# A change to a kernel

A Trainium2 kernel in raw Bass. Each change is traced through the code before it is run; then its result is given, and at the end why.

## The inputs

From the reference program:

~~~python
D_MODEL = 1024
BATCH = 1
SEQ = 1024
DEPTH = 1
DEC_BATCH = 8
DEC_SEQ = 8
PAST_LEN = 2048
PAGE_SIZE = 128
D_ATTN = D_MODEL // 2
D_CONV = D_MODEL - D_ATTN
HEAD_DIM = 64
N_HEADS = D_ATTN // HEAD_DIM
N_KV_HEADS = 2
KV_DIM = N_KV_HEADS * HEAD_DIM
WINDOW = 128
BLOCK = 128
CONV_WIDTH = 31
CONV_GROUPS = 8
MEM_LEN = 256
MEM_HEADS = 4
MEM_HEAD_DIM = D_MODEL // MEM_HEADS
N_GROUPS = 4
EXPERTS_PER_GROUP = 8
N_EXPERTS = N_GROUPS * EXPERTS_PER_GROUP
TOP_K = 2
D_EXPERT = D_MODEL // 4
D_IN = D_ATTN + 2 * KV_DIM + 2 * D_CONV
EPS = 1e-6
NEG_INF = -1e30
kernel_name = 'hymba_swa_conformer_hmoe_step'
~~~

The reference program's inputs, by name, type and shape:

~~~text
x_prompt: float32 [1, 1024, 1024]
x_sample: float32 [8, 8, 1024]
cache_swa_k: float32 [1, 8, 128, 2, 64]
cache_swa_v: float32 [1, 8, 128, 2, 64]
state_conv: float32 [1, 8, 30, 512]
cache_mem_k: float32 [1, 8, 256, 4, 256]
cache_mem_v: float32 [1, 8, 256, 4, 256]
mem_prompt: float32 [1, 256, 1024]
norm_mix_g: float32 [1, 1024]
w_in: float32 [1, 1024, 1792]
q_norm_g: float32 [1, 64]
k_norm_g: float32 [1, 64]
attn_sinks: float32 [1, 8]
conv_dw_w: float32 [1, 31, 512]
conv_dw_b: float32 [1, 512]
conv_ln_g: float32 [1, 512]
conv_ln_b: float32 [1, 512]
w_out: float32 [1, 1024, 1024]
norm_xa_g: float32 [1, 1024]
norm_mem_g: float32 [1, 1024]
w_mq: float32 [1, 1024, 1024]
w_mk: float32 [1, 1024, 1024]
w_mv: float32 [1, 1024, 1024]
mq_norm_g: float32 [1, 256]
mk_norm_g: float32 [1, 256]
w_mo: float32 [1, 1024, 1024]
norm_ffn_g: float32 [1, 1024]
w_router_group: float32 [1, 1024, 4]
b_router_group: float32 [1, 4]
w_router_expert: float32 [1, 1024, 32]
b_router_expert: float32 [1, 32]
w_exp_gate: float32 [1, 32, 1024, 256]
w_exp_up: float32 [1, 32, 1024, 256]
w_exp_down: float32 [1, 32, 256, 1024]
~~~

## The kernel

This version passes the check below. Parts that the changes do not touch are left out, as marked.

~~~python
import numpy as np
import concourse.bass as bass
from concourse import mybir
from contextlib import ExitStack
D = 1024
DC = D // 128
SEQ, DEC_B, DEC_T = 1024, 8, 8
NS = DEC_B * DEC_T
NTOK = SEQ + NS
HEADS, HD, KVH = 8, 64, 2
CONV, TAPS = 512, 31
CC = CONV // 128
# ... lines 13 to 15 left out
NG, EPG = 4, 8
NE, FE = 32, 256
NT = 9
PART = 32
NR = 24
OVER = 28
NSLOT = NR + OVER
NB = NR
EVEN = (NB + 1) // 2
POS = 256
# ... lines 26 to 36 left out
COLUMNS = [((3, 4, 0, 2), (2, 5, 0, 2)), ((2, 6, 0, 2), (3, 6, 0, 2)), ((1, 7, 0, 2), (3, 2, 0, 2)), ((3, 5, 0, 2), (0, 0, 0, 2)),
# ... lines 38 to 42 left out
BLOCKS = [0, 20, 1, 21, 22, 15, 11, 16, 2, 7, 3, 13, 14, 12, 23, 8, 4, 9, 19, 17, 18, 5, 10, 6]
FIRST = [rank_of(*b[0][0:2]) for b in COLUMNS]
SECOND = [rank_of(*b[1][0:2]) for b in COLUMNS if len(b) == 2]
FAR = [rank_of(0, 0), rank_of(0, 1)]
# ... lines 47 to 52 stand in the diff
          ("iota", POS), ("tri33", 33), ("tok", NT), ("thr", 8), ("o16", OVER)]
CAT = {}
# ... lines 55 to 72 left out
    rows = []
# ... lines 74 to 90 left out
    put("sel", np.tile(np.array(FIRST + SECOND + FAR, np.float32)[None, :], (128, 1)))
# ... lines 92 to 94 left out
def rows_of(s):
    return NS if s == 0 else 128
def weight_plan():
    need, uses = [], {}
    for n, at in enumerate(BLOCKS):
# ... lines 100 to 103 left out
    def place(w, u):
        slot[w] = u
        count[u] += 1
        landed[w] = count[u]
# ... lines 108 to 118 left out
def build(nc, i, o):
# ... lines 120 to 123 left out
    X = mybir.AxisListType.X
    ctx = ExitStack()
    with ctx:
        def sb(name, cols, dt=f32, rows=128):
# ... lines 128 to 130 left out
        W = sb("W", 38912)
        RIN, ROUT, RMQ, RMO = 0, 14336, 22528, 30720
        G = sb("G", 12800)
        cst = sb("cst", 256)
        ident, meanw = cst[:, 0:128], cst[:, 128:256]
# ... lines 136 to 140 left out
        br_bc = sb("br_bc", 36)
        dwT = sb("dwT", CC * TAPS)
        LG = sb("LG", NT * 36)
        WR = sb("WR", DC * 36)
        gate_1 = sb("gate_1", 1)
        idxs = sb("idxs", 4, i32)
        samp_i = sb("samp_i", NSLOT, i32)
        idx_i = sb("idx_i", NSLOT, i32)
# ... lines 149 to 153 left out
        def view(base, off, *dims):
            n = int(np.prod(dims))
            v = base[:, off:off + n]
            if len(dims) == 2:
                return v.rearrange("p (a b) -> p a b", a=dims[0])
            if len(dims) == 3:
                return v.rearrange("p (a b c) -> p a b c", a=dims[0], b=dims[1])
            if len(dims) == 4:
                return v.rearrange("p (a b c d) -> p a b c d", a=dims[0], b=dims[1], c=dims[2])
            return v
# ... lines 164 to 183 left out
        S = view(W, RMO, HEADS, 256)
# ... lines 185 to 214 left out
        Z3 = view(W, ROUT + 3072, D)
        H3 = view(W, ROUT + 4096, DC, 128)
# ... lines 217 to 228 left out
        def rc(name):
            lo = CAT[name][0] - CAT["tri"][0]
            return RC[:, lo:lo + CAT[name][1] - CAT[name][0]]
        tri, sel, caps, ones, iota, tri33, tok, thr, o16 = (rc(n) for n in ("tri", "sel", "caps", "ones", "iota", "tri33", "tok", "thr", "o16"))
# ... lines 233 to 239 left out
        RO, RP3, RM, RR, RQ, TABLE = tt(2, NE), tt(2, NE), tt(NE), tt(2, POS), tt(2, 2, NE), view(G, 12288, POS)
        T_EXP, T_GATE, T_FLAG, T_SAMP, T_TOK = tt(NG), tt(3), tt(NR), tt(NR), tt(NR)
        CNT, KEY, GCNT, GRANK, RANK, PERM, PSEL, OWN = tt(NE), tt(NE), tt(NG), tt(NG), tt(NE), tt(NE), tt(NSEL + 2), tt(1)
# ... lines 243 to 245 left out
        RA = view(W, ROUT + 8136, NE)
# ... lines 247 to 252 left out
        R_ROOM = view(G, 9216 - 128, 128)
        R_RANK, R_EXP, R_BASE, R_FL, R_ROW, R_GATE = (rt(2 * NT) for _ in range(6))
        RE2, RG8, RE3, R_EID = rt(2 * NT, NE), rt(2 * NT, 8), rt(OVER, NE), rt(OVER)
        R_TOK, R_FLAG, R_CAP = rt(OVER), rt(OVER), rt(NE)
# ... lines 257 to 262 stand in the diff
        WGU.append(view(W, RMQ, 2, 8192)[:, :, 6144:8192].rearrange("p g (c f) -> p g c f", c=DC))
        WGU.append(view(G, 4096, 2, DC, FE))
        WD = [view(W, a, 2, D) for _, a in SLOT] + [view(W, 12288, 2, D), view(G, 2048, 2, D)]
# ... lines 266 to 271 left out
        B = [ctx.enter_context(nc.psum_tensor(f"bank{k}", [128, 512], f32)) for k in range(8)]
# ... lines 273 to 289 left out
        M = {n: sem(n) for n in """c_in memg_in small_in bc_in win_in wout_in wmq_in wmo_in dist_in wr_in skv_in rconst_in
# ... lines 291 to 303 left out
        AFTER, ALIAS = {}, {}
        for name, (first, count) in {
# ... lines 306 to 349 left out
            "rt_done": ("ln2_done", NT),
            "lg_ready": ("ln3_done", NT),
            "h3_ready": ("ub_sig", NT),
            "r_hot": ("mk_normed", 4),
            "r_rank": ("mkt_done", 4),
            "r_rows": ("mkn_ready", 2),
# ... lines 356 to 361 stand in the diff
            "eid_ready": ("c_in", 16),
            "r_tt": ("skv_in", 80),
            "r_place": ("win_in", 64),
# ... lines 365 to 384 left out
        def bc(ap, n, axis):
            if axis == 2:
                return ap[:, :, None].to_broadcast([ap.shape[0], ap.shape[1], n])
            return ap[:, None, :].to_broadcast([ap.shape[0], n, ap.shape[1]])
# ... lines 389 to 415 left out
        def _(sp):
# ... lines 417 to 443 left out
            wr = view(WR, 0, DC, 36)
# ... lines 445 to 589 left out
        def _(pool):
# ... lines 591 to 643 left out
            def add_block(n):
                at = BLOCKS[n]
                pool.wait_ge(M["yb_readyA"], n + 1)
                pool.wait_ge(M["yb_readyD"], n + 1)
# ... lines 648 to 656 stand in the diff
                    pool.wait_ge(M["zt4_done"], 2 * n + 2)
                    at = BLOCKS[n + 2]
                    gather(idx_i[:, at:at + 1], zg_in[n % 2], ZG[n % 2])
                if n == 3:
                    pool.wait_ge(M["gate_ready"], 1)
# ... lines 662 to 669 left out
            with pool.If(total > 1):
                for n in range(NB - YBUFS, NB):
                    wait_add(pool, n)
                with pool.Fori(1, OVER + 1) as n:
                    pool.tensor_copy(idxs[:, 0:1], idx_i[:, bass.ds(n + (NR - 1), 1)])
                    pool.tensor_copy(idxs[:, 1:2], samp_i[:, bass.ds(n + (NR - 1), 1)])
                    pool.tensor_copy(gate_1[:, :], gate_s[:, bass.ds(n + (NR - 1), 1)]).then_inc(M["idx_copied"], 1)
# ... lines 677 to 688 left out
        def _(pe):
            pe.wait_ge(M["c_in"], 16)
            pe.wait_ge(M["memg_in"], 16)
            pe.transpose(B[6][:, 0:8], STAGE[0:8, :], ident[0:8, 0:8]).then_inc(M["vec_tdone"], 1)
# ... lines 693 to 719 left out
            def ln_variance(s3):
                n3 = rows_of(s3)
# ... lines 722 to 737 left out
            def ln_spread(s3):
                n3 = rows_of(s3)
# ... lines 740 to 782 left out
            for it in range(NT + 2):
# ... lines 784 to 797 left out
                if 0 <= s2 < NT:
# ... lines 799 to 819 left out
                    if s2 == 0:
                        for b in range(DEC_B):
                            rows, at = slice(32 * (b % 4), 32 * (b % 4) + 32), 256 * (b // 4)
                            for kv in range(KVH):
                                part = slice(64 * kv, 64 * kv + 64)
# ... lines 825 to 829 left out
                    else:
                        for j in range(4):
                            for kt in ([0] if s2 >= 2 else []) + [1]:
                                for kv in range(KVH):
                                    part = slice(64 * kv, 64 * kv + 64)
# ... lines 835 to 838 left out
                if 0 <= s3:
                    n3 = rows_of(s3)
# ... lines 841 to 903 left out
                if 0 <= s2 < NT:
# ... lines 905 to 912 left out
                    for k, kt in enumerate(kts):
# ... lines 914 to 917 left out
                        bank = B[2 if s2 == NT - 1 else 4] if k else B[0]
# ... lines 919 to 946 left out
                if 0 <= s2 < NT:
# ... lines 948 to 950 left out
                    if s2 == 0:
                        for part, kv in halves:
                            pe.matmul(B[6][part, 0:4 * NS], VV[0][0:n2, part], pt[0:n2, 1, kv, :], start=True, stop=False, skip_group_check=True)
                        for b in range(DEC_B):
                            cols = slice(32 * b, 32 * b + 32)
# ... lines 956 to 965 left out
            def turn_memory(b):
                pe.wait_ge(mk_in[b % 2], 16 * (b // 2 + 1))
                for mt in range(2):
                    for half, (got, done) in enumerate((("mkbA_ready", "mkb_tA"), ("mkbD_ready", "mkb_tD"))):
                        if b > 2:
                            pe.wait_ge(M[got], AFTER[got] + 2 * (b - 2) + mt - 1)
                        elif mt == 0:
                            pe.wait_ge(M["mk0_ready"], 8)
                        bank = B[(4 if mt == 0 else 0) + half]
                        for c in range(4):
                            k = 4 * half + c
                            mm = pe.transpose(bank[:, c * 128:(c + 1) * 128], MKB[b % 2][:, mt, k * 128:(k + 1) * 128], ident)
# ... lines 978 to 1013 stand in the diff
                if s1 < NT:
# ... lines 1015 to 1018 left out
                    if s1 >= 3:
                        pe.wait_ge(M["h3_ready"], AFTER["h3_ready"] + 2 * (s1 - 2))
                        pe.wait_ge(M["lg_ready"], AFTER["lg_ready"] + s1 - 2)
# ... lines 1022 to 1068 left out
                if 0 <= s2 < NT:
                    pe.wait_ge(M["p2_ready"], AFTER["p2_ready"] + s2 + 1)
                    if s1 >= 3:
                        pe.wait_ge(M["h3_ready"], AFTER["h3_ready"] + 2 * (s1 - 2))
                        pe.wait_ge(M["lg_ready"], AFTER["lg_ready"] + s1 - 2)
# ... lines 1074 to 1109 left out
                if s4 >= 0 and s3 != NT - 1:
                    route_table(s4)
                if 0 <= s3 < NT:
                    n3 = rows_of(s3)
                    pe.wait_ge(M["z3_ready"], AFTER["z3_ready"] + s3 + 1)
# ... lines 1115 to 1126 stand in the diff
                    if s2 == 0:
                        pe.wait_ge(M["wmo_in"], 64)
# ... lines 1129 to 1131 left out
                        for mm in product_pair(lambda c: OT2[:, c, 0:NS], DC, lambda c: [(B[2 + half], w_mo[:, c, 512 * half:512 * half + 512]) for half in range(2)]):
                            mm.then_inc(M["mo_done"], 1)
# ... lines 1134 to 1149 stand in the diff
            place(B[3], 0)
            pe.wait_ge(M["r_tot"], 1)
# ... lines 1152 to 1158 stand in the diff
                    for c in range(4):
                        k = 4 * half + c
                        mm = pe.transpose(B[half][:, c * 128:(c + 1) * 128], ZG[u][:, k * 128:(k + 1) * 128], ident)
                    yield mm
            def tiles_of(n):
                slots = [WSLOT[rank_of(*chunk[0:2])] for chunk in COLUMNS[BLOCKS[n]] for _ in range(chunk[3])]
# ... lines 1165 to 1180 left out
            def expert_step(n):
# ... lines 1182 to 1199 left out
                if n == 2:
                    pe.wait_ge(M["r_ov"], 1)
                    pe.matmul(B[5][:, 320:353], ROV[0:32, :], tri33[0:32, :], start=True, stop=True)
                    pe.matmul(B[5][:, 353:353 + NE], R_ROOM[0:32, :], ident[0:NE, 0:NE], start=True, stop=True).then_inc(M["r_base"], 1)
# ... lines 1204 to 1210 left out
                    pe.wait_ge(M["yb_readyA"], n)
                    pe.wait_ge(M["yb_readyD"], n)
# ... lines 1213 to 1219 stand in the diff
            weights_of(0, wgu_in, 32, [0] * SLOTS)
            gate_up(tiles_of(0), 0).then_inc(M["gu_done"], 1)
# ... lines 1222 to 1246 left out
        def _(act):
            act.wait_ge(M["vec_tdone"], 1)
            act.activation(cvec[:, 0:8], B[6][:, 0:8], ACT.Copy).then_inc(M["vec_ready"], 1)
# ... lines 1250 to 1253 left out
            for m in range(2):
# ... lines 1255 to 1259 left out
                if m == 0:
                    act.wait_ge(M["vec_tdone"], 2)
                    act.activation(cvec[:, 8:NV], B[6][:, 8:NV], ACT.Copy).then_inc(M["vec_ready"], 1)
                    act.activation(view(dwT, 0, CC, TAPS), B[6][:, 64:192].rearrange("p (c t) -> p c t", c=CC)[:, :, 0:TAPS], ACT.Copy).then_inc(M["vec_ready"], 1)
# ... lines 1264 to 1266 left out
                for half in range(2):
                    act.wait_ge(M["mv_done"], 2 * m + half + 1)
                    act.activation(MV[:, m, 512 * half:512 * half + 512], B[4 + half][:, :], ACT.Copy).then_inc(M["mv_ready"], 1)
                act.wait_ge(M["mkt_done"], 2 * m + 1)
                act.activation(MKT[:, 0:4, m * 128:(m + 1) * 128], B[6][:, :].rearrange("p (c t) -> p c t", c=4), ACT.Copy).then_inc(M["mktA_ready"], 1)
# ... lines 1272 to 1280 left out
            def build_diagonals(t0, t1):
                for t in range(t0, t1):
                    for c in range(CC):
                        at = c * TAPS + DVE_TAPS + t
                        act.activation(DIAG[:, t, c, :], ident, ACT.Copy, scale=dwT[:, at:at + 1]).then_inc(M["diag_ready"], 1)
# ... lines 1286 to 1304 left out
            for it in range(NT + 2):
# ... lines 1306 to 1343 left out
                if 0 <= s3:
                    n3 = rows_of(s3)
# ... lines 1346 to 1372 left out
                if s1 < NT:
# ... lines 1374 to 1380 left out
                    if s1 == 0:
                        for half in range(2):
                            act.wait_ge(M["skt_done"], half + 1)
                            act.activation(SKT[:, 4 * half:4 * half + 4, :], B[6 + half][:, :].rearrange("p (b t) -> p b t", b=4), ACT.Copy).then_inc(M["skt_ready"], 1)
# ... lines 1385 to 1392 left out
                if 0 <= s2 < NT:
# ... lines 1394 to 1396 left out
                    for k, kt in enumerate(kts):
# ... lines 1398 to 1401 left out
                        if s2 == 0:
                            act.activation(pt[0:nk, kt, 0, :], B[4 * k][0:nk, 0:256], ACT.Copy).then_inc(M["ptA_ready"], 1)
                        else:
                            bank = B[2 if s2 == NT - 1 else 4] if k else B[0]
                            act.activation(pt[:, kt, 0:4, :], bank[:, :].rearrange("p (h t) -> p h t", h=4), ACT.Copy).then_inc(M["ptA_ready"], 1)
                    if len(kts) == 2:
                        act.wait_ge(M["ptD_done"], seen + 2)
                        if s2 == 0:
                            act.activation(pt[0:n2, 1, 1, :], B[6][0:n2, 0:256], ACT.Copy).then_inc(M["ptA_ready"], 1)
                        else:
                            act.activation(pt[:, 1, 4:8, :], B[6][:, :].rearrange("p (h t) -> p h t", h=4), ACT.Copy).then_inc(M["ptA_ready"], 1)
# ... lines 1413 to 1433 left out
                if 0 <= s2 < NT:
                    act.wait_ge(M["pvA_done"], s2 + 1)
                    act.wait_ge(M["pvD_done"], s2 + 1)
                    if s2 >= 1:
                        act.wait_ge(M["wo_done"], 2 * s2)
                        act.activation(OT, B[6][:, :].rearrange("p (j t) -> p j t", j=4), ACT.Copy).then_inc(M["otA_ready"], 1)
                    else:
                        act.activation(OT[:, :, 0:NS].rearrange("p j (b t) -> p b j t", t=DEC_T),
                                       B[6][:, 0:4 * NS].rearrange("p (b j t) -> p b j t", b=DEC_B, j=4), ACT.Copy).then_inc(M["otA_ready"], 1)
                if it == NT + 1:
                    act.wait_ge(x1_in[1], 16)
                    act.wait_ge(M["ptD_done"], 2 * NT - 1)
# ... lines 1446 to 1452 stand in the diff
                s1, s2, s3, s4 = it, it - 1, it - 2, it - 3
                if 0 <= s4:
                    gate_exp(s4)
                if 0 <= s3 < NT:
                    n3 = rows_of(s3)
                    act.wait_ge(M["x2_ready"], AFTER["x2_ready"] + 2 * s3 + 2)
                    act.activation(SQ2[0:n3, :], XB(s3)[0:n3, :], ACT.Square, accum_out=st[0:n3, 40:41]).then_inc(M["z3_sq"], 1)
                if s2 == 0:
                    for b in range(2, DEC_B):
                        for mt in range(2):
                            act.wait_ge(M["mkb_tA"], AFTER["mkb_tA"] + 2 * b + mt + 1)
                            act.wait_ge(M["mkb_used"], b - 1)
                            act.activation(MKTB[b % 2][:, 0:4, mt * 128:(mt + 1) * 128], B[4 if mt == 0 else 0][:, :].rearrange("p (c t) -> p c t", c=4), ACT.Copy).then_inc(M["mkbA_ready"], 1)
                if 0 <= s2 < NT:
# ... lines 1467 to 1480 left out
                    if s2 == 0:
# ... lines 1482 to 1488 left out
                        act.activation(dst, src, ACT.Copy).then_inc(M["ot2A_ready"], 1)
                    else:
                        act.activation(PT2[:, 0, :, 0:n2], B[0][:, :].rearrange("p (h t) -> p h t", h=4)[:, :, 0:n2], ACT.Copy).then_inc(M["pt2A_ready"], 1)
                        act.wait_ge(M["pv2A_done"], AFTER["pv2A_done"] + s2)
                        act.wait_ge(M["mo_done"], AFTER["mo_done"] + 2 * s2)
                        act.activation(OT2[:, 0:4, 0:n2], B[6][:, :].rearrange("p (c t) -> p c t", c=4)[:, :, 0:n2], ACT.Copy).then_inc(M["ot2A_ready"], 1)
                if 1 <= s1 < NT:
                    n1 = rows_of(s1)
                    act.wait_ge(M["zt_done"], 2 * (s1 + NT + 3))
# ... lines 1498 to 1503 stand in the diff
                    if s3 >= 0:
# ... lines 1505 to 1508 left out
            def expert_step(n):
# ... lines 1510 to 1513 left out
                act.activation(AT[p], B[4 + p][:, 0:256].rearrange("p (c t) -> p c t", c=2), ACT.Copy).then_inc(M["at_ready"], 1)
# ... lines 1515 to 1517 left out
                act.activation(YB[n % YBUFS][:, 0:512], B[6][:, :], ACT.Copy).then_inc(M["yb_readyA"], 1)
# ... lines 1519 to 1522 left out
            with act.If(total > 1):
                with act.Fori(1, OVER + 1) as n:
# ... lines 1525 to 1527 left out
                    act.activation(AT[0], B[4][:, 0:256].rearrange("p (c t) -> p c t", c=2), ACT.Copy).then_inc(M["over_atr"], 1)
                    act.wait_ge(added[0], n * 32 + (ADDS0 - 32))
                    act.wait_ge(M["over_dn"], AFTER["over_dn"] + n * 2 - 1)
                    act.activation(YB[0][:, 0:512], B[6][:, :], ACT.Copy).then_inc(M["over_yA"], 1)
        @block.vector
        def _(dve):
            steps = [0]
            def link(ins):
                steps[0] += 1
                ins.then_inc(M["dve"], 1)
                dve.wait_ge(M["dve"], steps[0])
# ... lines 1539 to 1558 left out
            for m in range(2):
# ... lines 1560 to 1566 left out
                dve.tensor_reduce(st[:, 4:8], Z.rearrange("p (h d) -> p h d", h=MH), X, ALU.add).then_inc(M["mk_ssq"], 1)
# ... lines 1568 to 1604 left out
            def add_x1(s):
                n, xr = rows_of(s), XR[(s + 2) % 4]
                for half in range(2):
                    dve.wait_ge(M["wo_done"], 2 * s + half + 1)
                    cols = slice(512 * half, 512 * half + 512)
                    dve.tensor_tensor(xr[0:n, cols], B[half][held(s, half), :], xr[0:n, cols], ALU.add).then_inc(M["x1_ready"], 1)
            CUTS = [28, 40, 60, 68, 84, 116]
            for it in range(NT + 2):
# ... lines 1613 to 1663 left out
                if 0 <= s3:
                    n3 = rows_of(s3)
# ... lines 1666 to 1724 left out
                if s1 < NT:
# ... lines 1726 to 1745 left out
                    dve.tensor_tensor(kdst, kdst, bc(gk_bc[0:n1, :], KVH, 1), ALU.mult).then_inc(M["kn_ready"], 1)
                if s1 == NT:
                    dve.wait_ge(M["q2_sq"], AFTER["q2_sq"] + 2)
                    dve.tensor_reduce(st[0:NS, 32:36], Z[0:NS, :].rearrange("p (h d) -> p h d", h=MH), X, ALU.add).then_inc(M["q2_ssq"], 1)
# ... lines 1750 to 1752 left out
                    for half in range(2):
                        dve.tensor_tensor(QN2_S[0:NS, 2 * half:2 * half + 2, :], B[4 + half][held(0, half), :].rearrange("p (h d) -> p h d", h=2),
                                          bc(st[0:NS, 36 + 2 * half:38 + 2 * half], MHD, 2), ALU.mult).then_inc(M["q2n_ready"], 1)
# ... lines 1756 to 1770 left out
            def route_hot(s3):
                n = rows_of(s3)
                lg, top, key, sel = LG[0:n, 36 * s3:36 * s3 + 36], T_TOP[0:n, :], T_KEY[0:n, :], T_SEL[0:n, :]
                og = T_OG[0:n, :]
                def first_max(oh, x, best, w):
                    link(dve.tensor_reduce(best, x, X, ALU.max))
                    link(dve.scalar_tensor_tensor(key[:, 0:w], x, best, down8[0:n, 8 - w:8], ALU.is_equal, ALU.mult))
                    link(dve.tensor_reduce(top[:, 3:4], key[:, 0:w], X, ALU.max))
                    link(dve.tensor_scalar(oh, key[:, 0:w], top[:, 3:4], None, ALU.is_equal))
                if s3 == 0:
                    dve.wait_ge(M["rconst_in"], 16)
# ... lines 1782 to 1817 stand in the diff
                elif s4 == SORT_TILE:
                    a.then_inc(M["r_part"], 1)
# ... lines 1820 to 1825 stand in the diff
                near, far = bank[:, 320:320 + NSEL], bank[:, 320 + NSEL:322 + NSEL]
                second = near[:, NR:NSEL]
                link(dve.tensor_copy(dst[:, 0:NR], near[:, 0:NR]))
                lo, hi = LATE_FIRST[0], LATE_FIRST[-1] + 1
                dve.tensor_copy(dst[0:64, lo:hi], near[64:128, lo:hi])
                dve.tensor_copy(dst[0:96, FAR_FIRST:FAR_FIRST + 1], far[0:96, 0:1])
                lo, hi = HALVES[0], HALVES[-1] + 1
                link(dve.tensor_copy(dst[64:128, lo:hi], second[0:64, lo:hi]))
                for q in range(4):
                    lo, hi = QUARTER[q][0], QUARTER[q][-1] + 1
                    dve.tensor_copy(dst[96:128, lo:hi], second[32 * q:32 * q + 32, lo:hi])
                lo = QUARTER[4][0]
                return dve.tensor_copy(dst[96:128, lo:lo + 1], far[0:32, 1:2])
            def route_sort():
                link(dve.tensor_reduce(GCNT, CNT.rearrange("p (g e) -> p g e", g=NG), X, ALU.add))
                link(dve.scalar_tensor_tensor(GCNT, iota[:, 0:NG], -1.0 / 8, GCNT, ALU.mult, ALU.add))
                link(dve.scalar_tensor_tensor(KEY, iota[:, 0:NE], -1.0 / 64, CNT, ALU.mult, ALU.add))
                link(dve.tensor_tensor(GCMP, bc(GCNT, NG, 1), bc(GCNT, NG, 2), ALU.is_gt))
                link(dve.tensor_reduce(GRANK, GCMP, X, ALU.add))
                keys = KEY.rearrange("p (g e) -> p g e", g=NG)
                link(dve.tensor_tensor(ABOVE, keys[:, :, None, :].to_broadcast([128, NG, EPG, EPG]), keys[:, :, :, None].to_broadcast([128, NG, EPG, EPG]), ALU.is_gt))
# ... lines 1847 to 1856 stand in the diff
            def samples(dst, flag, src):
                link(dve.tensor_scalar(flag, src, float(SEQ), 2.0 * PAD_TOK, ALU.is_lt, ALU.mult))
                link(dve.scalar_tensor_tensor(dst, src, float(-SEQ), flag, ALU.add, ALU.add))
# ... lines 1860 to 1881 stand in the diff
                if s1 < NT:
                    n1 = rows_of(s1)
# ... lines 1884 to 1900 left out
                if 0 <= s3 < NT:
                    n3 = rows_of(s3)
# ... lines 1903 to 1906 left out
                    dve.tensor_scalar(by_row(Z3[0:n3, :], DC), XB(s3)[0:n3, :].rearrange("p (f c) -> p f c", c=DC), st[0:n3, 41:42], None, ALU.mult).then_inc(M["z3_ready"], 1)
                if 0 <= s2 < NT:
                    if s2 == 0:
# ... lines 1910 to 1914 left out
                        dve.tensor_tensor(S2S, S2S, bc(st[:, 82:84], MEM, 2), ALU.mult).then_inc(M["p2_ready"], 1)
# ... lines 1916 to 1926 left out
                    else:
# ... lines 1928 to 1935 left out
                        link(dve.reciprocal(st[0:n2, 82:86], st[0:n2, 58:62]))
                        dve.tensor_tensor(S2[0:n2, :, :], S2[0:n2, :, :], bc(st[0:n2, 82:86], MEM, 2), ALU.mult).then_inc(M["p2_ready"], 1)
                        dve.wait_ge(M["pt2D_done"], AFTER["pt2D_done"] + s2 + 1)
                        if s2 >= 2:
                            dve.wait_ge(M["pv2D_done"], AFTER["pv2D_done"] + s2 - 1)
# ... lines 1941 to 1946 stand in the diff
                if s2 >= NT:
                    route_rows(s4)
                if 0 <= s3 < NT:
                    for half in range(2):
# ... lines 1951 to 1960 stand in the diff
                        dve.wait_ge(M["q2_rs"], AFTER["q2_rs"] + s1)
                    dve.tensor_reduce(st[0:n1, 32:36], Z[0:n1, :].rearrange("p (h d) -> p h d", h=MH), X, ALU.add).then_inc(M["q2_ssq"], 1)
# ... lines 1963 to 1968 left out
                    for half in range(2):
                        dve.tensor_tensor(QN2[0:n1, 2 * half:2 * half + 2, :], B[4 + half][held(s1, half), :].rearrange("p (h d) -> p h d", h=2),
                                          bc(st[0:n1, 36 + 2 * half:38 + 2 * half], MHD, 2), ALU.mult).then_inc(M["q2n_ready"], 1)
# ... lines 1972 to 1981 stand in the diff
                        dve.wait_ge(M["mo_done"], AFTER["mo_done"] + 2 * s2 + half + 1)
                        cols = slice(512 * half, 512 * half + 512)
                        dve.tensor_tensor(xr[0:n2, cols], B[2 + half][held(s2, half), :], xr[0:n2, cols], ALU.add).then_inc(M["x2_ready"], 1)
                if s4 == SORT_TILE:
                    dve.wait_ge(M["r_eid"], AFTER["r_eid"] + 1)
                    dve.tensor_scalar(rid_i[0:1, :], B[1][0:1, 64:64 + NE], PAD_TOK, None, ALU.add).then_inc(M["eid_ready"], 1)
# ... lines 1988 to 1994 left out
            def route_bases():
                dve.wait_ge(M["r_base"], 1)
                link(dve.tensor_copy(RBASE, B[5][:, 320:353]))
                dve.tensor_copy(R_CAP, B[5][:, 353:353 + NE]).then_inc(M["r_taken"], 1)
# ... lines 1999 to 2114 left out
~~~

## The check

Each version is built for the chip and then run in the instruction-level simulator with its race detector on. The run must end, and the outputs must be finite and agree with the reference within bounds. A version can fail by a data race, a semaphore race, a deadlock, NaN or inf, wrong values, a read of memory that it has not written, or a refusal by the build. The simulator fills memory that was never written with NaN and refuses most reads of bytes that still belong to an earlier tile.

## Change 1, to the kernel above

~~~diff
--- before.py
+++ after.py
@@ -47,6 +47,7 @@
 LATE_FIRST = [k for k, b in enumerate(COLUMNS) if b[0][2] == 2]
 FAR_FIRST = [b[0] for b in COLUMNS].index((0, 0, 4, 3))
 HALVES = [k for k, b in enumerate(COLUMNS) if len(b) == 2 and b[1][3] == 2]
+assert BLOCKS[0] == 0 and [c[2:4] for c in COLUMNS[0]] == [(0, 2), (0, 2)]
 QUARTER = [[k for k, b in enumerate(COLUMNS) if len(b) == 2 and b[1][2:4] == (q, 1)] for q in range(5)]
 NSEL = len(FIRST) + len(SECOND)
 CONSTS = [("ident", 128), ("mean", 128), ("dist", 256), ("dist_s", 772), ("tri", 128), ("sel", NSEL + 2), ("caps", NE), ("ones", 128),
@@ -257,6 +258,7 @@
         RE4 = RE3.rearrange("p k e -> p (k e)")[:, 0:2 * NT * NE].rearrange("p (t e) -> p t e", e=NE)
         assert _r[0] <= 2048
         RRO, RQO = view(G, 9216, 2 * NT, 128), view(G, 11520, 2 * NT, 2, OVER)
+        LT = view(G, 12544, 128)
         gate_s = dwT[:, 0:NSLOT]
         SLOT = [(0, 4096), (6144, 10240), (RMQ, RMQ + 4096), (RMO, RMO + 4096)]
         WGU = [view(W, a, 2, DC, FE) for a, _ in SLOT]
@@ -356,6 +358,9 @@
             "r_acc": ("mktD_ready", 2),
             "r_table": ("vec_tdone", 2),
             "r_exp": ("sst_ready", 2),
+            "lt_ready": ("kT_ready", NT),
+            "rtt_done": ("kT_done", NT),
+            "r_odds": ("kn_ready", NT),
             "r_part": ("memg_in", 16),
             "r_perm": ("bc_in", 80),
             "r_eid": ("dist_in", 16),
@@ -648,9 +653,9 @@
                 if n >= 2:
                     wait_add(pool, n - 2)
                 add_rows(idx_i[:, at:at + 1], samp_i[:, at:at + 1], YB[n % YBUFS], added[n % YBUFS])
-            pool.wait_ge(M["route_ready"], 1)
             pool.wait_ge(M["z3_out"], 16 * NT)
             for n in range(2):
+                pool.wait_ge(M["route_ready"], n + 1)
                 gather(idx_i[:, BLOCKS[n]:BLOCKS[n] + 1], zg_in[n], ZG[n])
             for n in range(NB + 3):
                 if n + 2 < NB:
@@ -978,36 +983,54 @@
                         mm.then_inc(M[done], 1)
             def route_rank(s4):
                 n4 = rows_of(s4)
+                if s4:
+                    pe.wait_ge(M["r_gates"], s4)
+                    pe.matmul(B[3][:, 0:NE], ones, RA, start=True, stop=False)
                 pe.wait_ge(M["r_hot"], AFTER["r_hot"] + s4 + 1)
-                mm = pe.matmul(B[3][0:n4, 0:NE], tri[0:n4, 0:n4], RM[0:n4, :], start=True, stop=(s4 == 0))
-                if s4:
-                    mm = pe.matmul(B[3][:, 0:NE], ones, RA, start=False, stop=True)
-                mm.then_inc(M["r_rank"], 1)
+                pe.matmul(B[3][0:n4, 0:NE], tri[0:n4, 0:n4], RM[0:n4, :], start=(s4 == 0), stop=True).then_inc(M["r_rank"], 1)
+            def table_part(bank, c, n4):
+                for k in range(2):
+                    lo = 64 * c + NE * k
+                    mm = pe.matmul(bank[lo:lo + NE, 64:64 + POS], RQ[0:n4, k, c, :], RR[0:n4, k, :], start=True, stop=True, skip_group_check=True)
+                return mm
             def route_table(s4):
                 n4 = rows_of(s4)
                 pe.wait_ge(M["r_rows"], AFTER["r_rows"] + s4 + 1)
                 if s4 < NT - 1:
                     pe.wait_ge(M["r_gates"], s4 + 1)
-                cols = 2 if s4 < NT - 1 else 1
                 if s4 == SORT_TILE:
                     pe.wait_ge(M["r_part"], AFTER["r_part"] + 1)
                     pe.matmul(B[3][:, 320:320 + NE], ones, RA, start=True, stop=True)
-                for k in range(2):
-                    mm = pe.matmul(B[3][0:cols * NE, 64:64 + POS], RQ[0:n4, k, 0:cols, :].rearrange("p c e -> p (c e)"), RR[0:n4, k, :], start=(k == 0), stop=(k == 1))
+                mm = table_part(B[3], 0, n4)
+                if s4 < NT - 1:
+                    mm = table_part(B[3], 1, n4)
                 mm.then_inc(M["r_table"], 1)
+            def router(s3):
+                n3 = rows_of(s3)
+                wr = view(WR, 0, DC, 36)
+                pe.wait_ge(M["wr_in"], 32)
+                for c in range(DC):
+                    if c % 4 == 0:
+                        pe.wait_ge(M["h3_ready"], AFTER["h3_ready"] + 2 * s3 + c // 4 + 1)
+                    lo = 64 * (c % 2)
+                    mm = pe.matmul(B[1][lo:lo + 36, 0:n3], wr[:, c, :], H3[:, c, 0:n3], start=(c < 2), stop=(c >= DC - 2), skip_group_check=True)
+                mm.then_inc(M["rt_done"], 1)
+            def router_turn(s3):
+                n3 = rows_of(s3)
+                pe.wait_ge(M["lt_ready"], AFTER["lt_ready"] + s3 + 1)
+                pe.matmul(B[1][0:n3, 256:292], LT[0:36, 0:n3], ident[0:36, 0:36], start=True, stop=False)
+                pe.matmul(B[1][0:n3, 256:292], LT[64:100, 0:n3], ident[64:100, 64:100], start=False, stop=True).then_inc(M["rtt_done"], 1)
             def expert_numbers():
                 pe.wait_ge(M["r_perm"], AFTER["r_perm"] + 1)
                 pe.wait_ge(M["lg_ready"], AFTER["lg_ready"] + SORT_TILE + 2)
                 pe.matmul(B[1][0:1, 64:64 + NE], tok[0:NE, 1:2], PERM[0:NE, :], start=True, stop=True).then_inc(M["r_eid"], 1)
             def place(bank, lo):
-                rows = slice(lo, lo + NE)
+                rows = slice(lo, lo + 2 * NE)
                 pe.matmul(bank[:, 320:320 + NSEL], TABLE[rows, 0:128], PSEL[rows, 0:NSEL], start=True, stop=True)
                 pe.matmul(bank[:, 320 + NSEL:322 + NSEL], TABLE[rows, 128:POS], PSEL[rows, NSEL:NSEL + 2], start=True, stop=True).then_inc(M["r_place"], 1)
             def last_gates():
                 pe.wait_ge(M["r_gates"], NT)
-                for k in range(2):
-                    mm = pe.matmul(B[6][NE:2 * NE, 0:POS], RQ[:, k, 1, :], RR[:, k, :], start=(k == 0), stop=(k == 1))
-                mm.then_inc(M["r_gtable"], 1)
+                table_part(B[6], 1, 128).then_inc(M["r_gtable"], 1)
             pe.wait_ge(M["x1_ready"], 2 * NT)
             for it in range(1, NT + 3):
                 s1, s2, s3, s4 = it, it - 1, it - 2, it - 3
@@ -1115,12 +1138,12 @@
                     for half in range(2):
                         for c in range(4):
                             k = 4 * half + c
-                            mm = pe.transpose(B[half][:, c * 128:c * 128 + n3], Z3[0:n3, k * 128:(k + 1) * 128], ident[0:n3, 0:n3])
+                            mm = pe.transpose(B[1 - half][:, c * 128:c * 128 + n3], Z3[0:n3, k * 128:(k + 1) * 128], ident[0:n3, 0:n3])
                         mm.then_inc(M["z3t_done"], 1)
-                    if s3 == NT - 1:
-                        route_table(s4)
-                def output_half(half):
+                def output_half(half, turned=-1):
                     for c in range(DC):
+                        if c == 3 and turned >= 0:
+                            router_turn(turned)
                         mm = pe.matmul(B[2 + half][0:n2, :], OT2[:, c, 0:n2], w_mo[:, c, 512 * half:512 * half + 512], start=(c == 0), stop=(c == DC - 1))
                     mm.then_inc(M["mo_done"], 1)
                 if 0 <= s2 < NT:
@@ -1134,16 +1157,15 @@
                     else:
                         output_half(0)
                 if 0 <= s3 < NT:
-                    pe.wait_ge(M["h3_ready"], AFTER["h3_ready"] + 2 * s3 + 2)
-                    pe.wait_ge(M["wr_in"], 32)
-                    wr = view(WR, 0, DC, 36)
-                    for c in range(DC):
-                        mm = pe.matmul(B[1][0:n3, 0:36], H3[:, c, 0:n3], wr[:, c, :], start=(c == 0), stop=(c == DC - 1))
-                    mm.then_inc(M["rt_done"], 1)
+                    router(s3)
                 if 0 < s2 < NT:
                     if s4 >= 0:
                         pe.wait_ge(M["r_acc"], AFTER["r_acc"] + s4 + 1)
-                    output_half(1)
+                    output_half(1, s3)
+                elif s3 >= 0 and s3 < NT:
+                    router_turn(s3)
+                if s3 == NT - 1:
+                    route_table(s4)
                 if s4 == SORT_TILE:
                     expert_numbers()
             pe.wait_ge(M["r_tt"], AFTER["r_tt"] + 1)
@@ -1152,7 +1174,7 @@
             pe.matmul(B[5][0:32, 256:257], RA, ones[:, 0:1], start=True, stop=True).then_inc(M["r_cnt"], 1)
             last_gates()
             pe.wait_ge(M["r_tt"], AFTER["r_tt"] + 2)
-            place(B[6], NE)
+            place(B[6], 2 * NE)
             def turn_rows(n, u, rows_in, count, banks=(0, 1)):
                 pe.wait_ge(rows_in, count)
                 for half in range(2):
@@ -1213,7 +1235,7 @@
                 weights_of(n, wdn_in, 16, WDN_AFTER)
                 for mm in down(tiles_of(n), p):
                     mm.then_inc(M["dn_done"], 1)
-            pe.wait_ge(M["route_ready"], 1)
+            pe.wait_ge(M["route_ready"], 2)
             for mm in turn_rows(0, 0, zg_in[0], 16):
                 mm.then_inc(M["zt4_done"], 1)
             pe.wait_ge(M["hg_ready"], 2)
@@ -1446,7 +1468,7 @@
                     sum_sq(NT + 3, rows_of(1), XB(1))
             def gate_exp(s4):
                 lg = LG[0:rows_of(s4), 36 * s4:36 * s4 + 36]
-                act.wait_ge(M["r_hot"], AFTER["r_hot"] + s4 + 1)
+                act.wait_ge(M["r_odds"], AFTER["r_odds"] + s4 + 1)
                 act.activation(T_EXP[0:rows_of(s4), :], lg[:, 0:NG], ACT.Exp, accum_out=T_GATE[0:rows_of(s4), 0:1])
                 act.activation(T_GATE[0:rows_of(s4), 1:2], lg[:, 4:5], ACT.Exp).then_inc(M["r_exp"], 1)
             for it in range(NT + 3):
@@ -1498,6 +1520,11 @@
                     for half in range(2):
                         act.wait_ge(M["mq_done"], AFTER["mq_done"] + 2 * s1 + half + 1)
                         act.activation(Z[0:n1, 512 * half:512 * half + 512], B[4 + half][held(s1, half), :], ACT.Square).then_inc(M["q2_sq"], 1)
+                if 0 <= s3 < NT:
+                    n3 = rows_of(s3)
+                    act.wait_ge(M["rt_done"], AFTER["rt_done"] + s3 + 1)
+                    act.activation(LT[0:36, 0:n3], B[1][0:36, 0:n3], ACT.Copy)
+                    act.activation(LT[64:100, 0:n3], B[1][64:100, 0:n3], ACT.Copy).then_inc(M["lt_ready"], 1)
                 if 2 <= s1 + 1 < NT:
                     nxt = s1 + 1
                     act.wait_ge(x1_in[nxt % 4], 16 * (nxt // 4 + 1))
@@ -1782,36 +1809,34 @@
                     link(dve.memset(RA, 0.0))
                     link(dve.memset(TABLE[0:NE, :], PAD_TOK))
                     link(dve.memset(TABLE[NE:2 * NE, :], 0.0))
+                    link(dve.memset(TABLE[2 * NE:4 * NE, :], 0.0))
                     link(dve.tensor_scalar(down8, iota[:, 0:8], -1.0, 8.0, ALU.mult, ALU.add))
                 dve.wait_ge(M["lg_ready"], AFTER["lg_ready"] + s3 + 1)
                 first_max(og, lg[:, 0:NG], top[:, 0:1], NG)
-                link(dve.tensor_scalar(lg[:, 0:NG], lg[:, 0:NG], top[:, 0:1], None, ALU.subtract))
-                link(dve.tensor_scalar(sel, lg[:, NG:NG + EPG], og[:, 0:1], None, ALU.mult))
-                for g in range(1, NG):
-                    link(dve.scalar_tensor_tensor(sel, lg[:, NG + EPG * g:NG + EPG * g + EPG], og[:, g:g + 1], sel, ALU.mult, ALU.add))
+                own = RP3[0:n, 0, :]
+                link(dve.tensor_tensor(own.rearrange("p (g e) -> p g e", g=NG), lg[:, NG:36].rearrange("p (g e) -> p g e", g=NG), bc(og, EPG, 2), ALU.mult))
+                link(dve.tensor_reduce(sel, own.rearrange("p (g e) -> p e g", g=NG), X, ALU.add))
                 first_max(T_O[0:n, 0, :], sel, top[:, 1:2], EPG)
                 link(dve.scalar_tensor_tensor(sel, T_O[0:n, 0, :], -3e38, sel, ALU.mult, ALU.add))
                 first_max(T_O[0:n, 1, :], sel, top[:, 2:3], EPG)
                 for k in range(2):
                     link(dve.tensor_tensor(RO[0:n, k, :].rearrange("p (g e) -> p g e", g=NG), bc(og, EPG, 2), bc(T_O[0:n, k, :], NG, 1), ALU.mult))
-                link(dve.tensor_tensor(lg[:, 4:5], top[:, 2:3], top[:, 1:2], ALU.subtract))
                 dve.tensor_tensor(RM[0:n, :], RO[0:n, 0, :], RO[0:n, 1, :], ALU.add).then_inc(M["r_hot"], 1)
+                link(dve.tensor_scalar(lg[:, 0:NG], lg[:, 0:NG], top[:, 0:1], None, ALU.subtract))
+                dve.tensor_tensor(lg[:, 4:5], top[:, 2:3], top[:, 1:2], ALU.subtract).then_inc(M["r_odds"], 1)
             def route_rows(s4):
                 n = rows_of(s4)
-                keep, gate = LG[0:n, 36 * s4 + 5:36 * s4 + 9], LG[0:n, 36 * s4 + 9:36 * s4 + 11]
-                part = T_GATE[0:n, :]
+                keep = LG[0:n, 36 * s4 + 5:36 * s4 + 9]
                 link(dve.tensor_scalar(RQ[0:n, :, 0, :], RO[0:n], tok[0:n, s4:s4 + 1], None, ALU.mult))
                 dve.wait_ge(M["r_rank"], AFTER["r_rank"] + s4 + 1)
                 link(dve.tensor_tensor(RP3[0:n], RO[0:n], bc(B[3][0:n, 0:NE], 2, 1), ALU.mult))
                 link(dve.tensor_reduce(keep[:, 0:2], RP3[0:n], X, ALU.add))
                 link(dve.tensor_scalar(RR[0:n, 0, :], iota[0:n, :], keep[:, 0:1], None, ALU.is_equal))
                 dve.tensor_scalar(RR[0:n, 1, :], iota[0:n, :], keep[:, 1:2], None, ALU.is_equal).then_inc(M["r_rows"], 1)
-                dve.wait_ge(M["r_exp"], AFTER["r_exp"] + s4 + 1)
-                link(dve.tensor_scalar(part[:, 2:3], part[:, 1:2], 1.0, part[:, 0:1], ALU.add, ALU.mult))
-                link(dve.reciprocal(gate[:, 0:1], part[:, 2:3]))
-                link(dve.tensor_tensor(gate[:, 1:2], gate[:, 0:1], part[:, 1:2], ALU.mult))
-                link(dve.tensor_scalar(RQ[0:n, 0, 1, :], RO[0:n, 0, :], gate[:, 0:1], None, ALU.mult))
-                dve.tensor_scalar(RQ[0:n, 1, 1, :], RO[0:n, 1, :], gate[:, 1:2], None, ALU.mult).then_inc(M["r_gates"], 1)
+            def route_shares(s4):
+                n = rows_of(s4)
+                keep, gate = LG[0:n, 36 * s4 + 5:36 * s4 + 9], LG[0:n, 36 * s4 + 9:36 * s4 + 11]
+                part = T_GATE[0:n, :]
                 a = dve.tensor_tensor(RA[0:n, :], RA[0:n, :], RM[0:n, :], ALU.add)
                 if s4 == NT - 1:
                     a.then_inc(M["r_tot"], 1)
@@ -1820,6 +1845,12 @@
                     dve.wait_ge(M["r_part"], AFTER["r_part"] + 1)
                 else:
                     link(a)
+                dve.wait_ge(M["r_exp"], AFTER["r_exp"] + s4 + 1)
+                link(dve.tensor_scalar(part[:, 2:3], part[:, 1:2], 1.0, part[:, 0:1], ALU.add, ALU.mult))
+                link(dve.reciprocal(gate[:, 0:1], part[:, 2:3]))
+                link(dve.tensor_tensor(gate[:, 1:2], gate[:, 0:1], part[:, 1:2], ALU.mult))
+                link(dve.tensor_scalar(RQ[0:n, 0, 1, :], RO[0:n, 0, :], gate[:, 0:1], None, ALU.mult))
+                dve.tensor_scalar(RQ[0:n, 1, 1, :], RO[0:n, 1, :], gate[:, 1:2], None, ALU.mult).then_inc(M["r_gates"], 1)
                 link(dve.tensor_tensor(RP3[0:n], RO[0:n], bc(iota[0:n, 0:NE], 2, 1), ALU.mult))
                 link(dve.tensor_reduce(keep[:, 2:4], RP3[0:n], X, ALU.add))
             def place_blocks(dst, bank):
@@ -1847,10 +1878,11 @@
                 ranks = RANK.rearrange("p (g e) -> p g e", g=NG)
                 link(dve.tensor_reduce(ranks, ABOVE, X, ALU.add))
                 link(dve.scalar_tensor_tensor(ranks, bc(GRANK, EPG, 2), float(EPG), ranks, ALU.mult, ALU.add))
-                link(dve.tensor_tensor(RP3[0:64], ident[0:64, 0:64].rearrange("p (k e) -> p k e", k=2), bc(RANK[0:64, :], 2, 1), ALU.mult))
-                link(dve.tensor_reduce(OWN[0:64, :], RP3[0:64].rearrange("p k e -> p (k e)"), X, ALU.add))
+                own4 = RR[:, 1, 0:128]
+                link(dve.tensor_tensor(own4.rearrange("p (k e) -> p k e", k=4), ident.rearrange("p (k e) -> p k e", k=4), bc(RANK, 4, 1), ALU.mult))
+                link(dve.tensor_reduce(OWN, own4, X, ALU.add))
                 dve.tensor_scalar(PERM[0:NE, :], iota[0:NE, 0:NE], OWN[0:NE, :], None, ALU.is_equal).then_inc(M["r_perm"], 1)
-                link(dve.tensor_scalar(PSEL[0:64, :], sel[0:64, :], OWN[0:64, :], None, ALU.is_equal))
+                link(dve.tensor_scalar(PSEL, sel, OWN, None, ALU.is_equal))
                 dve.wait_ge(M["r_perm"], AFTER["r_perm"] + 1)
                 link(dve.tensor_tensor(KEY[0:NE, :], PERM[0:NE, :], caps[0:NE, :], ALU.mult))
                 link(dve.tensor_reduce(cap_e[0:NE, :], KEY[0:NE, :], X, ALU.add))
@@ -1860,22 +1892,25 @@
             def route_add(s4):
                 dve.wait_ge(M["r_table"], AFTER["r_table"] + s4 + 1)
                 if s4 < NT - 1:
-                    link(dve.tensor_tensor(TABLE[0:2 * NE, :], TABLE[0:2 * NE, :], B[3][0:2 * NE, 64:64 + POS], ALU.add))
+                    link(dve.tensor_tensor(TABLE, TABLE, B[3][:, 64:64 + POS], ALU.add))
                 if s4 == SORT_TILE:
                     link(dve.tensor_copy(CNT, B[3][:, 320:320 + NE]))
                 if s4 == NT - 1:
-                    dve.tensor_tensor(TABLE[0:NE, :], TABLE[0:NE, :], B[3][0:NE, 64:64 + POS], ALU.add).then_inc(M["r_tt"], 1)
+                    dve.tensor_tensor(TABLE[0:2 * NE, :], TABLE[0:2 * NE, :], B[3][0:2 * NE, 64:64 + POS], ALU.add).then_inc(M["r_tt"], 1)
                     dve.wait_ge(M["r_place"], AFTER["r_place"] + 1)
+                    dve.tensor_copy(idx_i[0:64, 0:1], B[3][0:64, 320:321])
+                    dve.tensor_copy(idx_i[64:128, 0:1], B[3][0:64, 320 + NR:321 + NR]).then_inc(M["route_ready"], 1)
                     link(place_blocks(T_TOK, B[3]))
-                    dve.tensor_copy(idx_i[:, 0:NR], T_TOK).then_inc(M["route_ready"], 1)
-                    dve.wait_ge(M["r_gtable"], 1)
-                    dve.tensor_tensor(TABLE[NE:2 * NE, :], TABLE[NE:2 * NE, :], B[6][NE:2 * NE, 0:POS], ALU.add).then_inc(M["r_tt"], 1)
-                    samples(T_SAMP, T_FLAG, T_TOK)
-                    dve.tensor_copy(samp_i[:, 0:NR], T_SAMP)
-                    dve.wait_ge(M["r_place"], AFTER["r_place"] + 2)
-                    place_blocks(gate_s, B[6]).then_inc(M["gate_ready"], 1)
+                    dve.tensor_copy(idx_i[:, 1:NR], T_TOK[:, 1:NR]).then_inc(M["route_ready"], 1)
                 else:
                     dve.sem_inc(M["r_acc"], 1)
+            def last_gates():
+                dve.wait_ge(M["r_gtable"], 1)
+                dve.tensor_tensor(TABLE[2 * NE:4 * NE, :], TABLE[2 * NE:4 * NE, :], B[6][2 * NE:4 * NE, 64:64 + POS], ALU.add).then_inc(M["r_tt"], 1)
+                samples(T_SAMP, T_FLAG, T_TOK)
+                dve.tensor_copy(samp_i[:, 0:NR], T_SAMP)
+                dve.wait_ge(M["r_place"], AFTER["r_place"] + 2)
+                place_blocks(gate_s, B[6]).then_inc(M["gate_ready"], 1)
             norm_z(NT + 3, rows_of(1), XB(1))
             for it in range(1, NT + 3):
                 s1, s2, s3, s4 = it, it - 1, it - 2, it - 3
@@ -1941,6 +1976,7 @@
                         dve.tensor_copy(PT2[:, 1, :, 0:n2], B[1][:, :].rearrange("p (h t) -> p h t", h=4)[:, :, 0:n2]).then_inc(M["pt2D_ready"], 1)
                         if s4 >= 0:
                             route_rows(s4)
+                            route_shares(s4)
                         dve.wait_ge(M["pv2D_done"], AFTER["pv2D_done"] + s2)
                         dve.wait_ge(M["mo_done"], AFTER["mo_done"] + 2 * s2)
                         dve.tensor_copy(OT2[:, 4:8, 0:n2], B[7][:, :].rearrange("p (c t) -> p c t", c=4)[:, :, 0:n2]).then_inc(M["ot2D_ready"], 1)
@@ -1951,10 +1987,15 @@
                         dve.wait_ge(M["z3t_done"], AFTER["z3t_done"] + 2 * s3 + half + 1)
                         if s3:
                             dve.wait_ge(M["rt_done"], AFTER["rt_done"] + s3)
-                        src = B[half][:, :].rearrange("p (c t) -> p c t", c=4)[:, :, 0:n3]
+                        src = B[1 - half][:, :].rearrange("p (c t) -> p c t", c=4)[:, :, 0:n3]
                         dve.tensor_tensor(H3[:, 4 * half:4 * half + 4, 0:n3], src, gain(V_FFN + 4 * half, 4, n3), ALU.mult).then_inc(M["h3_ready"], 1)
-                if s4 >= 0:
+                if s2 >= NT and s4 < NT - 1:
+                    route_shares(s4)
+                elif s4 >= 0:
                     route_add(s4)
+                if s4 == NT - 1:
+                    route_shares(s4)
+                    last_gates()
                 if s1 < NT:
                     dve.wait_ge(M["q2_sq"], AFTER["q2_sq"] + 2 * s1 + 2)
                     if s1:
@@ -1972,10 +2013,12 @@
                 if s4 == SORT_TILE:
                     route_sort()
                 if 0 <= s3 < NT:
-                    dve.wait_ge(M["rt_done"], AFTER["rt_done"] + s3 + 1)
-                    dve.tensor_tensor(LG[0:n3, 36 * s3:36 * s3 + 36], B[1][0:n3, 0:36], br_bc[0:n3, :], ALU.add).then_inc(M["lg_ready"], 1)
+                    dve.wait_ge(M["rtt_done"], AFTER["rtt_done"] + s3 + 1)
+                    dve.tensor_tensor(LG[0:n3, 36 * s3:36 * s3 + 36], B[1][0:n3, 256:292], br_bc[0:n3, :], ALU.add).then_inc(M["lg_ready"], 1)
                 if 0 <= s3 < NT:
                     route_hot(s3)
+                if s3 == NT - 1:
+                    route_add(s4)
                 if 0 <= s2 < NT:
                     xr = XB(s2)
                     for half in range(2):
~~~

### Trace

1. The hunks, in order.
- New assert on `BLOCKS[0]` and `COLUMNS[0]`.
- New `LT = view(G, 12544, 128)`.
- Aliases `lt_ready`, `rtt_done`, `r_odds` on `kT_ready`, `kT_done`, `kn_ready`, base NT.
- Pool: the `route_ready` wait moves into the gather loop, value n+1.
- PE `route_rank`: the `ones`×`RA` matmul goes first, behind `r_gates`.
- PE `table_part`: four 32-partition outputs, columns 64:320, each `start=True`.
- PE `router`: transposed logits into `B[1]` partitions 0:36 and 64:100. `router_turn`: two matmuls into `B[1][0:n3, 256:292]`.
- `place` contracts 64 rows; `last_gates` uses `B[6]`.
- Z3 transposes swap banks to `B[1 - half]`.
- `router_turn` sits inside `output_half(1)` or alone; `route_table(7)` moves later.
- `place(B[6], 2*NE)`; PE waits `route_ready` 2.
- ACT: `gate_exp` waits `r_odds`; two copies `B[1]` to `LT`.
- DVE: a third `TABLE` memset, `route_hot` rewritten, `route_shares` split off, `route_sort` on 128 partitions, `route_add` split from `last_gates`, calls reordered, logits read from columns 256:292.

2. The assert. `BLOCKS[0]` is 0 and `COLUMNS[0]` is `((3, 4, 0, 2), (2, 5, 0, 2))`, so both `c[2:4]` equal (0, 2). It holds.

3. `LT`. `TABLE` is `G[12288:12544]`, `LT` is `G[12544:12672]`, and `G` has 12800 columns. `RQO` ends at 11520 + 18·2·28 = 12528, short of `LT`. ACT writes rows 0:36 and 64:100, columns 0:n3, exactly what `router_turn` reads after `lt_ready`. ACT's queue is strict FIFO and the increment sits on the second copy. The next tile's copy waits `rt_done`, raised by a matmul later than the previous `router_turn` matmuls, and matmuls complete in program order. Other views of `G` are left out.

4. `TABLE` initial values. The memsets leave rows 0:32 at `PAD_TOK`, rows 32:128 at 0. The new layout is `lo = 64*c + NE*k`: tokens at 0 and 32, gates at 64 and 96. `place(B[3], 0)` sums rows 0:64 through `PSEL`; `OWN[p]` is `RANK[p % 32]`, so rows e and 32+e select alike. An empty position yields `PAD_TOK` + 0, as before; a filled one has a token in only one of the two rows. The sum is unchanged.

5. `table_part` flags. Each matmul writes its own quadrant with `start=True, stop=True`; nothing accumulates. The output base partitions are 0, 32, 64, 96, all listed as legal column tile positions. The count matmul into columns 320:352 loses only its bits, and `CNT` is copied from intact data.

6. `router` accumulation. c = 0, 1 start on partitions 0:36 and 64:100, quadrants 0-1 and 2-3; c = 2..7 alternate and add. The Trainium skill, page "PSUM — Partial Sum Buffer", states that groups in different quadrants of one bank are independent, so neither start clears the other. Does c = 0 overwrite `B[1]` while DVE reads it? Half 0 now lives in `B[1]`, and c = 0 waits `h3_ready` 2·s3+1, raised by the DVE read of `B[1 - 0]`. c = 4 waits for half 1. For s3 = 8 the values are +17 and +18, the last DVE raises.

7. `router_turn`. Both matmuls write `B[1][0:n3, 256:292]`, one accumulation group. The first has `LT[0:36]` and `ident[0:36, 0:36]`, start partition 0, K = 36. The second has `LT[64:100]` and `ident[64:100, 64:100]`, start partition 64, K = 36. The Trainium skill, page "TensorE: Matmul & The Clock Gate", states that the row of the tile position comes from where the operands start in SBUF, and that matmuls in distinct row groups run concurrently. These two are therefore row tiles 0 and 64. Does anything separate them? The only wait, `lt_ready`, precedes both; the first carries no increment and the second follows at once. The Trainium skill, page "PSUM — Partial Sum Buffer", states that different row tiles may not access one bank at the same time, that software must synchronise them, and that such writes into one bank and quadrant raise the collision error at four or more fp32 columns. Here there are 36 columns, the same bytes, on quadrants 0-1 for s3 = 0 (n3 = 64) and all four afterwards. Program-order completion does not prevent overlap. This is a bank conflict, first reached at it = 2, s3 = 0, s2 = 1, where `output_half(1, 0)` calls `router_turn(0)` at c == 3.

8. `route_rank`. For s4 ≥ 1 the wait `r_gates ≥ s4` follows the linked `RA` add of tile s4−1 in `route_shares`. The add of tile s4 comes after `route_rows` waits `r_rank`, so `RA` is not overwritten early. At s4 = 0 only the `tri` matmul runs, with `start=True`, n4 = 64; later tiles have 128 rows in both matmuls. The call site is left out.

9. Tail order, NT = 9. At it = 10 (s2 = 9, s3 = 8, s4 = 7) DVE runs `route_rows(7)`, H3, `route_shares(7)`, and after `route_hot(8)` calls `route_add(7)`. PE runs `router(8)`, `router_turn(8)` through the `elif`, then `route_table(7)`, which needs `r_rows` and `r_gates` 8, both raised before DVE waits `rtt_done`. No cycle. Does `route_hot(8)` disturb `route_table(7)`? It writes `RO`, `RM`, `RP3`; the table reads `RQ`, `RR`. At it = 11 `route_rows(8)` rewrites `RQ` only after `route_add(7)` waited `r_table`. Then `route_add(8)` raises `r_tt` 1 and `route_ready` 1, 2; `route_shares(8)` raises `r_tot` and `r_gates` 9, which PE awaits after `place(B[3], 0)`. `route_add` is still called once per s4 from 0 to 8.

10. `route_ready`. Column 0 of `idx_i` is written by two copies, the second incrementing to 1; gather 0 reads column `BLOCKS[0]` = 0. Gather 1 reads column 20 after value 2, raised by the `1:NR` copy. The copies match `place_blocks` for a half-and-half column: `near[0:64, 0]` and `second[0:64, 0]` at 320 + NR.

11. `r_odds` and `own4`. `gate_exp(s4)` reads `lg[:, 0:NG]` and `lg[:, 4:5]`, both written before the `r_odds` increment; `lg[:, 4:5]` is overwritten only after the linked `own` product has read it. `route_sort` overwrites `RR[:, 1, 0:128]` after `route_add(s4)` waited for that tile's table, provided `SORT_TILE` is below 7; its value and the counts of the three aliased semaphores are left out.

12. Weighing. The counts, the tail order and the table arithmetic close on printed lines. The one open fault is step 7: two back-to-back matmuls from row tiles 0 and 64 into the same bytes of `B[1]` with no wait between them, on every trip from s3 = 0. It holds on every schedule. The forecast is a PSUM bank conflict reported at the first `router_turn`.

Verdict before the run: it fails with a data race (chance of passing: 35 in 100).

### Result

The version failed with a data race.

~~~text
PsumBankConflict: PSUM bank conflict (core 0): PE WRITE(bank1) and the earlier PE WRITE(bank1) both use PSUM bank 1, partitions 0-31, and nothing orders them: the earlier instruction is PE instruction #1572 and engine PE is only synchronized with PE instructions through #1568. PSUM collision: two Tensor Engine matmuls from different row tiles (stationary operands at SBUF partitions 0 and 64, tiling mode 64x64) write the same PSUM bank quadrant (partitions 0-63 and 0-63) without ordering. The PE array runs different row tiles of one tiling mode concurrently; on trn2 this is NRT error 1004 (PSUM_COLLISION) at 4 or more fp32 columns per matmul and silently wrong sums at 1-2 columns.
Prior Instruction I-3825 :  PE Matmult wait:S[kT_ready]>=10 out=[dt.float32@bank1_set+256:[[512, 64], [1, 36]]] in=[dt.float32@cst_set:[[256, 36], [1, 36]], dt.float32@G_set+12544:[[12800, 36], [1, 64]]] start_tensor_calc=True stop_tensor_calc=False tile_size=(64, 64) tile_position=(0, 0) 
Current Instruction I-3826 :  PE Matmult out=[dt.float32@bank1_set+256:[[512, 64], [1, 36]]] in=[dt.float32@cst_set+16448:[[256, 36], [1, 36]], dt.float32@G_set+831744:[[12800, 36], [1, 64]]] start_tensor_calc=False stop_tensor_calc=True tile_size=(64, 64) tile_position=(64, 0)  update:S[kT_done]++1
~~~

## Trying a fix

Step 7: I-3825 and I-3826 are `router_turn`'s matmuls, row tiles 0 and 64, sharing bank 1. The second must wait on a counted first. Likewise `route_rank(8)` likely writes `B[3]` while `route_add(7)` reads it, because `r_hot` now precedes that add; `r_acc` orders them.

~~~diff
--- before.py
+++ after.py
@@ -986,4 +986,5 @@
                 if s4:
                     pe.wait_ge(M["r_gates"], s4)
+                    pe.wait_ge(M["r_acc"], AFTER["r_acc"] + s4)
                     pe.matmul(B[3][:, 0:NE], ones, RA, start=True, stop=False)
                 pe.wait_ge(M["r_hot"], AFTER["r_hot"] + s4 + 1)
@@ -1019,5 +1020,6 @@
                 n3 = rows_of(s3)
                 pe.wait_ge(M["lt_ready"], AFTER["lt_ready"] + s3 + 1)
-                pe.matmul(B[1][0:n3, 256:292], LT[0:36, 0:n3], ident[0:36, 0:36], start=True, stop=False)
+                pe.matmul(B[1][0:n3, 256:292], LT[0:36, 0:n3], ident[0:36, 0:36], start=True, stop=False).then_inc(M["rtt_done"], 1)
+                pe.wait_ge(M["rtt_done"], AFTER["rtt_done"] + 2 * s3 + 1)
                 pe.matmul(B[1][0:n3, 256:292], LT[64:100, 0:n3], ident[64:100, 64:100], start=False, stop=True).then_inc(M["rtt_done"], 1)
             def expert_numbers():
@@ -2014,5 +2016,5 @@
                     route_sort()
                 if 0 <= s3 < NT:
-                    dve.wait_ge(M["rtt_done"], AFTER["rtt_done"] + s3 + 1)
+                    dve.wait_ge(M["rtt_done"], AFTER["rtt_done"] + 2 * s3 + 2)
                     dve.tensor_tensor(LG[0:n3, 36 * s3:36 * s3 + 36], B[1][0:n3, 256:292], br_bc[0:n3, :], ALU.add).then_inc(M["lg_ready"], 1)
                 if 0 <= s3 < NT:
~~~

The second turn matmul now starts only after the first has completed, and DVE waits for both increments, 2·s3+2. The `r_acc` wait asks for `route_add(s4-1)`, whose table matmul PE has already issued, so no cycle should arise. Further faults may be hidden in left-out lines: the call site of `route_rank`, other views of `G` over `LT`, and the counts of the aliased semaphores. A pass is likelier than not. Chance of passing: 72 in 100.

The patched version passed the check.

The run confirms the counted order between the row tiles: the pass cures the conflict, though the patched version was not run on a chip. The wait is not the only cure: one matmul over both row ranges, with the gap rows zeroed and a right operand that holds an identity at rows 0:36 and again at rows 64:100, would also do. The `r_acc` hunk guesses at a left-out call site; no run tested it alone, and up to s4 = 7 it repeats waits in the loop.

## Why change 1 failed

The deciding rule comes from the message and from the Trainium skill, page "PSUM — Partial Sum Buffer": different row tiles may not write one bank at once, and software must synchronise them. Both put the collision error at four or more columns, so a chip would be harmed too (not run). Before the change, eight matmuls with 128 contraction rows each formed the logits from a single row tile.

The trace in hindsight. Step 7 decided it, with the right pair, bank, columns and trip. Step 9's count, that `route_add` is still called once per s4 from 0 to 8, holds: at it = 10 the call under `if s3 == NT - 1` covers 7. Step 12 claims too much in saying that the counts and the tail order close on printed lines. `route_hot(8)` now precedes `route_add(7)`, so the `r_hot` wait in `route_rank(8)` no longer covers that read of `B[3]`. Whether a left-out wait did is not shown, and the failing run stopped before the tail. Steps 3, 8 and 11 also rested on left-out lines: other views of `G`, the `route_rank` call site, `SORT_TILE` and the alias counts. The patched version passed with all of these as they stand.

To carry over. When two matmuls write the same PSUM bank and quadrant, compare the start partitions of their SBUF operands: different row tiles of one tiling mode, here 0 and 64, can run concurrently, so order them with a semaphore wait, give each row tile its own bank, or use a single matmul spanning both row ranges.
